# A change to a kernel

A Trainium2 kernel in Tile. Each change is traced through the code before it is run; then its result is given, and at the end why.

## The inputs

From the reference program:

~~~python
D_MODEL = 1024
BATCH = 1
SEQ = 512
DEPTH = 1
CHUNK = 64
EPS = 1e-6
D_A = D_MODEL
CONV_A = 3
D_B = D_MODEL
LRU_HEADS = 16
LRU_BW = D_B // LRU_HEADS
CONV_B = 4
LRU_C = 8.0
D_C = D_MODEL
RWKV_HEAD = 64
RWKV_HEADS = D_C // RWKV_HEAD
R_W = 64
R_A = 64
R_V = 32
R_G = 128
LNX_EPS = RWKV_HEAD * 1e-5
D_FF = 4 * D_MODEL
N_BRANCH = 3
COLS_A = 3 * D_A
COLS_B = 2 * D_B
COLS_GATE = N_BRANCH * D_MODEL
COLS_C = 3 * D_C + R_W + R_A + R_G
N_IN = COLS_A + COLS_B + COLS_GATE + COLS_C
DEPTH_2 = 2
GRID_W = 64
Q_BLOCK = 128
ROPE_THETA = 10000.0
MLA_HEADS = 8
MLA_Q_LORA = 512
MLA_KV_LORA = 256
MLA_NOPE = 64
MLA_ROPE = 32
MLA_V = 64
GQA_Q_HEADS = 8
GQA_KV_HEADS = 2
GQA_HEAD_DIM = 64
DIFF_HEADS = 8
DIFF_QK = 64
DIFF_V = 2 * DIFF_QK
REL_BUCKETS = 32
REL_MAX_DIST = 128
MOE_GROUPS = 4
MOE_EXPERTS_PER_GROUP = 8
MOE_EXPERTS = MOE_GROUPS * MOE_EXPERTS_PER_GROUP
MOE_TOP_K = 2
MOE_HIDDEN = 512
MOE_BLOCK = 128
AB_IN = sum(AB_SPLITS)
C_OUT = DIFF_HEADS * DIFF_V
def setup_inputs(seed=0):
    out = dict(first_inputs(seed))
    for name, value in second_inputs(seed + 1).items():
        if name != "x":
            out[name + "_2"] = value
    return out
def setup_inputs(seed=0):
    import zlib
    import numpy as np
    out = dict(_drawn_inputs(seed))
    spreads = {}
    factors = {'merge_b': 8.0,
     'lru_conv_b': 5.93,
     'lru_ba': 8.0,
     'lru_bi': 8.0,
     'rwkv_w2': 8.0,
     'rwkv_a0': 3.889,
     'rwkv_a2': 3.914,
     'rwkv_kk': 3.74,
     'rwkv_ka': 3.554,
     'rwkv_lnx_g': 3.142,
     'rwkv_lnx_b': 8.0,
     'norm_mix_2': 8.0,
     'norm_ffn_2': 4.076,
     'ab_q_a_norm_2': 8.0,
     'ab_w_qb_2': 3.135,
     'ab_kv_a_norm_2': 8.0,
     'ab_mla_qn_2': 8.0,
     'ab_mla_kn_2': 8.0,
     'ab_gqa_qn_2': 8.0,
     'ab_gqa_kn_2': 8.0,
     'c_qn_2': 8.0,
     'c_kn_2': 8.0,
     'c_lam_q1_2': 6.641,
     'c_lam_k1_2': 3.791,
     'c_lam_q2_2': 5.016,
     'c_lam_k2_2': 200.0,
     'c_subln_2': 8.0,
     'moe_b_group_2': 5.707,
     'moe_b_expert_2': 7.805}
    for name, (base, spread) in spreads.items():
        noise = np.random.default_rng([zlib.crc32(name.encode()), seed]).standard_normal(out[name].shape)
        drawn = base * np.exp(spread * noise) if base else spread * noise
        out[name] = __import__('jax').numpy.asarray(drawn.astype(out[name].dtype))
    for name, factor in factors.items():
        out[name] = (out[name] * factor).astype(out[name].dtype)
    return out
~~~

## The kernel

This version passes the check below. Parts that the changes do not touch are left out, as marked.

~~~python
import math
from contextlib import ExitStack
import numpy as np
import concourse.bass as bass
import concourse.tile as tile
from concourse import mybir
F32 = mybir.dt.float32
F32R = mybir.dt.float32r
I32 = mybir.dt.int32
AF = mybir.ActivationFunctionType
ALU = mybir.AluOpType
AX = mybir.AxisListType
PSUM = bass.MemoryType.PSUM
DRAM = bass.MemoryType.DRAM
P = 128
# ... lines 16 to 18 left out
L = 32
FIRST_ORDER = [(n[0], int(n[1])) for n in "a0 r0 r1 a1 r2 r3 a2 c0 c1 r4 r5 a3 a4 c2 c3 r6 r7 a5 c4 c5 a6 a7 c6 c7".split()]
NCH = T // L
# ... lines 22 to 35 left out
def lay_out_first(i):
# ... lines 37 to 52 left out
    for j in range(NJ):
        for o in (base, base + D, base + 2 * D, D, 2 * D, 0, 3 * D, 4 * D, 5 * D, 6 * D, 7 * D):
            order.append(np.arange(o + j * P, o + (j + 1) * P))
    win = np.stack([np.ascontiguousarray(w_in[:, o]).reshape(NJ, P, P).transpose(1, 0, 2).reshape(P, D) for o in order])
    bd = []
    for n in ("lru_wa", "lru_wi"):
# ... lines 59 to 63 left out
        bd.append(b)
# ... lines 65 to 74 left out
def shape_constants():
    ident = np.eye(P, dtype=np.float32)
# ... lines 77 to 79 left out
    s, t = np.meshgrid(np.arange(L), np.arange(L), indexing="ij")
    m = np.concatenate([(s < t), (s <= t)], axis=1).astype(np.float32)
    mask = np.tile(m, (4, 1))
    reset = np.zeros((P, NCH, L + 1), np.float32)
    reset[:, :, 0] = 1
    return dict(ident=ident, blk=blk, mask=mask, reset=reset.reshape(P, -1))
class Ctx:
    pass
def split3(nc, hi, lo, full, eng_lo=None):
    nc.scalar.activation(hi, full, AF.Copy)
# ... lines 90 to 94 left out
def row_squares(nc, K, ss, x, b, half, eng=None, junk=None):
# ... lines 96 to 100 left out
def inv_rms(nc, K, ss, b, n=D, eps=1e-6, scale=None):
# ... lines 102 to 107 left out
    nc.gpsimd.tensor_tensor(r, v, K.mhalf, op=ALU.pow)
    return r
def sums(K, name):
    return K.small.tile([P, 4, 2], F32, tag="ss" + name, name="ss" + name)
def weights(nc, K):
    while len(K.got) < 2 and K.plan:
# ... lines 114 to 124 left out
        K.got.append((wh, wl))
    return K.got.pop(0)
def plan(K, w, gate=None):
    K.plan += [(w[i], gate) for i in range(w.shape[0])]
def to_channels(nc, K, ps, xn, k):
    pt = ps.tile([P, T], F32, tag="mm", name="pt")
    for b in range(4):
        nc.tensor.transpose(pt[:, b * P:(b + 1) * P], xn[:, b, k * P:(k + 1) * P], K.ident)
    return pt
def channels(nc, K, ps, xn, gain, shift=None):
    for k in range(NJ):
        pt = to_channels(nc, K, ps, xn, k)
        if shift is None:
            nc.scalar.activation(K.hh[:, k], pt, AF.Copy, scale=gain(k))
# ... lines 139 to 144 left out
def first_block(tc, K, d, stage=9, dbg=None):
# ... lines 146 to 149 left out
    pool2 = lambda name, bufs=1, **k: es2.enter_context(tc.tile_pool(name=name, bufs=bufs, **k))
    cst = pool2("cst1")
    ps = pool2("ps1", 3, space=PSUM)
    psx = pool2("psx1", 2, space=PSUM)
# ... lines 154 to 165 left out
    mask = load([P, 2 * L], d["mask"], "mask", eng=nc.scalar)
    reset = load([P, NCH * (L + 1)], d["reset"], "reset", eng=nc.scalar)
    ident = K.ident
# ... lines 169 to 179 left out
    rk = pool2("rk", 4)
# ... lines 181 to 224 left out
    nc.vector.scalar_tensor_tensor(cen, blk, -1.0 / 64, ident, op0=ALU.mult, op1=ALU.add)
# ... lines 226 to 228 left out
    K.plan, K.got = [(d["win"][i], None) for i in order], []
# ... lines 230 to 248 left out
    def side(g, wait=0):
        sides.append([g, wait])
    def shift(out, src, mu, om):
        nc.scalar.activation(out, src, AF.Copy, scale=om)
# ... lines 253 to 262 left out
    NB = 2
    vz = [cst.tile([P, NCH, NB, 64], F32, name=f"vz{i}") for i in range(2)]
# ... lines 265 to 274 left out
    def head_sums(sq, w, c, op):
        a = psx.tile([P, 4, 2], F32, tag="x", name="hsum")
# ... lines 277 to 280 left out
        nc.gpsimd.tensor_tensor(r, r, K.mhalf.unsqueeze(1).to_broadcast([P, 4, 2]), op=ALU.pow)
# ... lines 282 to 284 left out
    def head_turn(rb):
        o = psx.tile([P, T], F32, tag="x", name="hrb")
        for b in range(4):
            nc.tensor.transpose(o[:, b * P:(b + 1) * P], rb[:, b * P:(b + 1) * P], ident)
        return o
    def rkv(j, st):
        jj = j % NB
# ... lines 292 to 297 left out
        z = psx.tile([P, T], F32, tag="x", name="z")
# ... lines 299 to 302 left out
        az = psx.tile([P, T], F32, tag="x", name="az")
        nc.tensor.matmul(az, w2a2[64:], xwa[64:], start=True, stop=True, tile_position=(64, 0))
        ta = wtile("ta")
        nc.scalar.activation(ta, az, AF.Tanh, scale=0.5, bias=DV("hrwkv_a0", j))
        mixed("k", 1)
        ks = t_["k"]
        sq = wtile("sq")
        nc.scalar.activation(sq, ks, AF.Square, scale=V("rwkv_kk", j))
        wc = rk.tile([P, NCH, L + 1], F32, tag="wc", name="wc", bufs=1)
        wi = rk.tile([P, NCH, L + 1], F32, tag="wi", name="wi", bufs=1)
        f2 = lambda t: t.rearrange("p c l -> p (c l)")
        y3 = th.rearrange("p (c l) -> p c l", l=L)
        q = wc[:, :, 1:]
        nc.gpsimd.memset(wc[:, :, 0:1], 0.0)
        nc.gpsimd.tensor_scalar(th, th, -0.5 * EC, -0.5 * EC, op0=ALU.mult, op1=ALU.add)
        nc.vector.scalar_tensor_tensor(q, y3, EXPC[4] / EXPC[5], y3, op0=ALU.add, op1=ALU.mult)
        for n in (3, 2, 1, 0):
            nc.vector.scalar_tensor_tensor(q, q, EXPC[n] / EXPC[5], y3, op0=ALU.add, op1=ALU.mult)
        nc.vector.tensor_scalar(q, q, EXPC[5], 1.0, op0=ALU.mult, op1=ALU.add)
        mixed("r", 0)
        rs = t_["r"]
        rb = head_sums(sq, blk2, 1e-24, ALU.max)
        nc.vector.tensor_tensor_scan(f2(wc), f2(wc), reset, 0.0, op0=ALU.mult, op1=ALU.add)
        nc.vector.reciprocal(wi, wc)
        nc.gpsimd.tensor_copy(st["wl"][:, jj], wc[:, :, L:L + 1].rearrange("p c l -> p (c l)"))
        kp = wtile("kp")
        nc.gpsimd.tensor_scalar(kp, ta, DV("hrwkv_ka", j), DV("1rwkv_ka", j), op0=ALU.mult, op1=ALU.add)
        nc.vector.tensor_tensor(kp, kp, ks, op=ALU.mult)
        nc.gpsimd.tensor_scalar(ta, ta, 0.5, 0.5, op0=ALU.mult, op1=ALU.add)
        mixed("v", 2)
        vs = t_["v"]
        def rest():
            rn = head_turn(rb)
            kk = ks
            nc.vector.scalar_tensor_tensor(kk, ks, V("rwkv_kk", j), rn, op0=ALU.mult, op1=ALU.mult)
            c3 = lambda t: t.rearrange("p (c l) -> p c l", l=L)
            ar = rk.tile([P, NCH, 2, L], F32, tag="ar", name="ar")
            bk = rk.tile([P, NCH, 2, L], F32, tag="bk", name="bk", bufs=1)
            nc.vector.scalar_tensor_tensor(ar[:, :, 0], c3(kk), -1.0, wc[:, :, 0:L], op0=ALU.mult, op1=ALU.mult)
            nc.gpsimd.tensor_tensor(ar[:, :, 1], c3(rs), wc[:, :, 1:], op=ALU.mult)
            nc.vector.tensor_tensor(kk, kk, ta, op=ALU.mult)
            nc.vector.tensor_tensor(bk[:, :, 0], c3(kk), wi[:, :, 1:], op=ALU.mult)
            nc.gpsimd.tensor_tensor(bk[:, :, 1], c3(kp), wi[:, :, 1:], op=ALU.mult)
            nc.vector.scalar_tensor_tensor(kp, kp, V("rwkv_rk", j), rs, op0=ALU.mult, op1=ALU.mult)
            yield 4
            bo = psx.tile([P, T], F32, tag="x", name="bo")
            nc.tensor.matmul(bo, blk, kp, start=True, stop=True)
            bv = rk.tile([P, T], F32, tag="bv", name="bv")
            nc.vector.tensor_tensor(bv, bo, vs, op=ALU.mult)
            MT = rk.tile([P, NCH, 2 * L], F32, tag="MT", name="MT")
            BK = rk.tile([P, NCH, 64], F32, tag="BK", name="BK")
            for hb in range(2):
                if hb:
                    yield
                pm = psx.tile([P, 8, 2 * L], F32, tag="x", name="pm")
                for c8 in range(8):
                    if c8 == 4:
                        yield
                    c = hb * 8 + c8
                    for h in range(2):
                        q = slice(64 * h, 64 * h + 64)
                        nc.tensor.matmul(pm[q, c8], bk[q, c].rearrange("p a l -> p (a l)"),
                                         ar[q, c].rearrange("p a l -> p (a l)"), start=True, stop=True,
                                         tile_position=(64 * h, 64 * h))
                nc.vector.tensor_tensor(MT[:, hb * 8:hb * 8 + 8], pm, mask.unsqueeze(1).to_broadcast([P, 8, 2 * L]), op=ALU.mult)
            for h in range(2):
                q = slice(64 * h, 64 * h + L)
                nc.sync.dma_start(st["ad"][jj, h].rearrange("c s t -> s c t"), MT[q, :, 0:L])
            yield
            for hb in range(2):
                if hb:
                    yield
                pb = psx.tile([P, 8, 64], F32, tag="x", name="pb")
                for c8 in range(8):
                    if c8 == 4:
                        yield
                    c = hb * 8 + c8
                    for h in range(2):
                        q = slice(64 * h, 64 * h + 64)
                        nc.tensor.matmul(pb[q, c8], bk[q, c].rearrange("p a l -> p (a l)"), ident[q, q], start=True, stop=True,
                                         tile_position=(64 * h, 64 * h))
                nc.scalar.activation(BK[:, hb * 8:hb * 8 + 8], pb, AF.Copy)
            yield
            for hb in range(2):
                if hb:
                    yield
                pb = psx.tile([P, 8, 64], F32, tag="x", name="pvt")
                for c8 in range(8):
                    if c8 == 4:
                        yield
                    c = hb * 8 + c8
                    for h in range(2):
                        q = slice(64 * h, 64 * h + 64)
                        o = slice(64 * h + 32, 64 * h + 64)
                        nc.tensor.matmul(pb[o, c8], vs[q, c * L:(c + 1) * L], cen[q, q], start=True, stop=True,
                                         tile_position=(64 * h, 64 * h + 32))
                for h in range(2):
# ... lines 400 to 432 stand in the diff
            st["BK"].append(BK)
            st["bv"].append(bv)
        def then():
            yield from rest()
            if jj == NB - 1:
                side(batch(j // NB))
        side(then())
    def solve(st):
        n = NB * 2 * NCH
        at = tp.tile([n, L, L], F32, tag="at", name="at", bufs=1)
        xt = tp.tile([n, L, L], F32, tag="xt", name="xt", bufs=1)
        tm = tp.tile([n, L * L // 4 + 16], F32, tag="tm", name="tm", bufs=1)
        nc.sync.dma_start(at, st["ad"].rearrange("j h c s t -> (j h c) s t"))
        nc.gpsimd.memset(xt, 0.0)
        nc.gpsimd.memset(xt.rearrange("p s t -> p (s t)")[:, 0:L * L:L + 1], 1.0)
        for t in range(L - 1, 0, -1):
            w = L - t
            m = tm[:, :t * w].rearrange("p (s c) -> p s c", c=w)
            nc.vector.tensor_tensor(m, at[:, 0:t, t:t + 1].to_broadcast([n, t, w]),
                                    xt[:, t:t + 1, t:].to_broadcast([n, t, w]), op=ALU.mult)
# ... lines 453 to 494 stand in the diff
        ys = [psx.tile([P, T], F32, tag="y", name="y") for _ in range(NB)]
        heads = [(jj, h, slice(64 * h, 64 * h + 64)) for jj in range(NB) for h in range(2)]
        for c in range(NCH):
            uv = Vz[:, c]
            if c:
                for jj, h, q in heads:
                    nc.tensor.matmul(psr[64 * h:64 * h + 32, 0, jj], st["MT"][jj][q, c, 0:L], u0[q, jj], start=True, stop=True,
                                     tile_position=(64 * h, 64 * h))
                uv = tp.tile([P, NB, 64], F32, tag="uv", name="uv")
                nc.vector.tensor_tensor(uv, psr[:, 0], Vz[:, c], op=ALU.add)
            if c < NCH - 1:
                for jj, h, q in heads:
                    nc.tensor.matmul(psr[q, 1, jj], st["BK"][jj][q, c], uv[q, jj], start=True, stop=True,
                                     tile_position=(64 * h, 64 * h))
                un = tp.tile([P, NB, 64], F32, tag="un", name="un")
                wl = st["wl"][:, :, c:c + 1].to_broadcast([P, NB, 64])
                if c:
                    nc.vector.tensor_tensor(un, psr[:, 1], u0, op=ALU.add)
                    nc.vector.tensor_tensor(un, un, wl, op=ALU.mult)
                else:
                    nc.vector.tensor_tensor(un, psr[:, 1], wl, op=ALU.mult)
            for jj, h, q in heads:
                oo = ys[jj][q, c * L:(c + 1) * L]
                if c:
                    nc.tensor.matmul(oo, u0[q, jj], st["ar"][jj][q, c, 1], start=True, stop=False, tile_position=(64 * h, 64 * h))
                nc.tensor.matmul(oo, uv[q, jj], st["MT"][jj][q, c, L:], start=c == 0, stop=True, tile_position=(64 * h, 64 * h))
            u0 = un
        return ys
    gc, m_d = {}, set()
    def rwkv_out(j, st, y):
        ysb = wtile("ysb")
        nc.scalar.activation(ysb, y, AF.Copy)
        sq = wtile("sq")
        nc.scalar.activation(sq, ysb, AF.Square)
        yield 2
        rb = head_sums(sq, blk2m, 64 * 1e-5, ALU.add)
        yield 4
        rn = head_turn(rb)
        nc.vector.tensor_tensor(ysb, ysb, rn, op=ALU.mult)
        nc.gpsimd.tensor_scalar(ysb, ysb, V("rwkv_lnx_g", j), V("rwkv_lnx_b", j), op0=ALU.mult, op1=ALU.add)
        nc.gpsimd.tensor_tensor(ysb, ysb, st["bv"][j % NB], op=ALU.add)
        gg = psx.tile([P, T], F32, tag="x", name="gg")
        nc.tensor.matmul(gg, wpart(d["g2"][:, j * P:(j + 1) * P], "g2"), xg, start=True, stop=True)
        nc.vector.tensor_tensor(ysb, ysb, gg, op=ALU.mult)
        yield
        while j not in m_d:
            yield
        m_ = reload_m(j)
        while j not in gc:
            yield
        nc.vector.scalar_tensor_tensor(ysb, gc.pop(j), 1.0, ysb, op0=ALU.add, op1=ALU.mult)
        nc.gpsimd.tensor_tensor(m_, m_, ysb, op=ALU.add)
        m_t[j] = m_
        if j < NJ - 2:
            nc.sync.dma_start(dm[j], m_)
    dm = K.dram.tile([NJ, P, T], F32, name="dm")
    def reload_m(j):
        m_ = wtile("m")
        nc.sync.dma_start(m_, dm[j])
# ... lines 554 to 558 left out
    def lru(j, u, r_):
        lru_w = tp.tile([P, 2, P], F32, tag="lruw", name="lruw")
        nc.scalar.dma_start(lru_w, d["lru_w"][:, :, j])
        ga = psx.tile([P, T], F32, tag="x", name="ga")
# ... lines 563 to 565 left out
        gi = psx.tile([P, T], F32, tag="x", name="gi")
# ... lines 567 to 572 left out
        for _ in range(3):
# ... lines 574 to 580 left out
        hb = r_["hb"] = wtile("hb")
        nc.vector.tensor_tensor_scan(hb, aa, u, 0.0, op0=ALU.mult, op1=ALU.add)
        yield
    def abg(j):
# ... lines 585 to 587 left out
        nc.scalar.activation(cs, o, AF.Copy)
# ... lines 589 to 600 left out
        nc.gpsimd.memset(xb[:, 0:3], 0.0)
        nc.scalar.activation(xb[:, 3:], o, AF.Copy)
        u = wtile("u")
        nc.gpsimd.tensor_scalar(u, xb[:, 3:], V("cb3", j), V("lru_conv_b", j), op0=ALU.mult, op1=ALU.add)
        for t in range(3):
            nc.vector.scalar_tensor_tensor(u, xb[:, t:t + T], V(f"cb{t}", j), u, op0=ALU.mult, op1=ALU.add)
        r_ = {}
        side(lru(j, u, r_), 3)
        o = dense(i0 + 4, "gb")
        g2_ = wtile("gb2")
        nc.scalar.activation(g2_, o, AF.Square)
        nc.gpsimd.tensor_scalar(g2_, g2_, math.sqrt(2 / math.pi) * 0.044715, math.sqrt(2 / math.pi), op0=ALU.mult, op1=ALU.add)
        nc.vector.tensor_tensor(g2_, g2_, o, op=ALU.mult)
        nc.scalar.activation(g2_, g2_, AF.Tanh)
        nc.vector.scalar_tensor_tensor(g2_, g2_, 1.0, o, op0=ALU.add, op1=ALU.mult)
        hb = r_["hb"]
        nc.gpsimd.tensor_tensor(hb, hb, g2_, op=ALU.mult)
        t = gate(dense(i0 + 5, "ga"), j, "a")
        m_ = wtile("m")
        nc.vector.scalar_tensor_tensor(m_, t, 1.0, ya, op0=ALU.add, op1=ALU.mult)
        if dbg and "qa" in dbg:
            nc.sync.dma_start(dbg["qa"][j], m_)
        t = gate(dense(i0 + 6, "gb"), j, "b")
        nc.vector.scalar_tensor_tensor(hb, t, 1.0, hb, op0=ALU.add, op1=ALU.mult)
        if dbg and "qb" in dbg:
            nc.sync.dma_start(dbg["qb"][j], hb)
        nc.gpsimd.tensor_tensor(m_, m_, hb, op=ALU.add)
        nc.sync.dma_start(dm[j], m_)
        m_d.add(j)
    def new_state(b):
# ... lines 631 to 637 stand in the diff
        solve(st)
        yield 24
        yield from apply_solved(st)
        yield
        ys = chain(st)
        yield 28
        for j in range(NB):
            side(rwkv_out(NB * b + j, st, ys[j]))
            yield 4
    for kind, j in FIRST_ORDER:
        if kind == "r":
            if j % NB == 0:
                sts[j // NB] = new_state(j // NB)
            rkv(j, sts[j // NB])
        elif kind == "a":
            abg(j)
        else:
            gc[j] = gate(dense(2 + 11 * j + 10, "gc"), j, "c")
        if (kind, j) == ("a", 1) and "c_oh" in d:
            bias_rows(tc, K, d, wtile, psx)
    while sides:
        step()
    for j in range(NJ - 2):
        m_t[j] = reload_m(j)
    if stage == 1:
        for j in range(NJ):
            nc.sync.dma_start(dbg["m"][j], m_t[j])
    for j in range(NJ):
        nc.scalar.activation(hh[:, j], m_t[j], AF.Copy, scale=0.5)
        nc.vector.scalar_tensor_tensor(hl[:, j], m_t[j], 0.5, hh[:, j].bitcast(F32), op0=ALU.mult, op1=ALU.subtract)
    es2.close()
    x = K.x = K.es.enter_context(tc.tile_pool(name="xp", bufs=1, reuse_waits="tile")).tile([P, 4, D], F32, name="x")
    K.tmp = K.es.enter_context(tc.tile_pool(name="tmp", bufs=2, reuse_waits="tile"))
    K.es_gm = ExitStack()
# ... lines 672 to 687 left out
    def tick():
        n_tick[0] += 1
        for _ in range(1 + n_tick[0] % 2):
# ... lines 691 to 694 left out
    def rows_product(w, n, lhs, first_row=0, accs=(psa, psa), done=None):
        for half in range(2):
            acc = [accs[half].tile([P, T], F32, tag="acc" if accs[half] is psa else "mm", name="acc") for _ in range(4)]
            for i in range(n // 2):
                wh, wl = weights(nc, K)
                tick()
                for b in range(4):
                    t = slice(b * P, (b + 1) * P)
                    for q in range(2):
                        ah, al = lhs(2 * i + q)
                        c = slice(q * T, (q + 1) * T)
# ... lines 706 to 731 left out
    def up(g):
        gh = gp.tile([P, G, T], F32R, tag="gh", name="gh")
        gl = gp.tile([P, G, T], F32R, tag="gl", name="gl")
        for q in range(G):
# ... lines 736 to 738 left out
            for k in range(NJ):
                c = slice(k * P, (k + 1) * P)
# ... lines 741 to 747 left out
    def final(b, half):
        c = slice(half * T, (half + 1) * T)
# ... lines 750 to 752 left out
        if half:
# ... lines 754 to 756 left out
            K.r1.append(r1)
    K.r1 = []
# ... lines 759 to 762 left out
    for g in range(4):
        nxt = up(g + 1) if g < 3 else None
        if g == 3:
            for _ in side:
# ... lines 767 to 784 left out
def second_constants():
    t = np.arange(T)
    mc, ms = _rope(t, 32)
    rc, rs = _rope(t // 64, 32)
    cc, cs = _rope(t % 64, 32)
    return dict(rope_m=np.ascontiguousarray(np.stack([_tok(mc), _tok(ms)], 1)),
                rope_g=np.ascontiguousarray(np.stack([_tok(np.stack([rc, cc], 1)), _tok(np.stack([rs, cs], 1))], 1)))
# ... lines 792 to 800 left out
    one = np.ones(32, np.float32)
# ... lines 802 to 819 left out
def ada(tc, K, d, tp, ps):
# ... lines 821 to 829 left out
    K.norms = K.cg.tile([P, 4 * NJ], F32, name="norms")
    nc.scalar.dma_start(K.norms, d["norms"])
    ones = K.ones
    K.mod = []
    for l in range(2):
        mod = K.cg.tile([P, 6, NJ], F32, name=f"mod{l}")
        for q in range(6):
            acc = tp.tile([P, D], F32, tag="adac", name="adac", bufs=2)
            for k in range(NJ):
                yield
# ... lines 840 to 849 left out
        K.mod.append(mod)
# ... lines 851 to 855 left out
def row_half(nc, K, o, out, col, h):
    for k in range(4):
        nc.tensor.matmul(o[:, k * P:(k + 1) * P], col[:, 4 * h + k:4 * h + k + 1].to_broadcast([P, P]), K.ident, start=True, stop=True)
    nc.scalar.activation(out[:, h * T:(h + 1) * T], o, AF.Copy)
def row_of(nc, K, ps, out, col):
    for h in range(2):
        row_half(nc, K, ps.tile([P, T], F32, tag="mm", name="rowp"), out, col, h)
def open_wp(tc, K, l):
    K.es_wp = ExitStack()
    K.wp = K.es_wp.enter_context(tc.tile_pool(name=f"wp{l}", bufs=2, side="right", reuse_waits="tile"))
# ... lines 866 to 891 left out
def tok_product(nc, K, psa, n, kper, nk, lhs):
    acc = [psa.tile([P, T], F32, tag="acc", name="acc")[:, :n] for _ in range(4)]
    for i in range(nk // kper):
        wh, wl = weights(nc, K)
        for b in range(4):
            t = slice(b * P, (b + 1) * P)
            for q in range(kper):
                k = i * kper + q
                ah, al = lhs(k)
                c = slice(q * n, (q + 1) * n)
# ... lines 902 to 907 left out
    nc.gpsimd.tensor_tensor(out, out, K.mhalf.to_broadcast(list(out.shape)), op=ALU.pow)
def residual(nc, K, psa, x, lhs, ss, between):
    for half in range(2):
        c = slice(half * T, (half + 1) * T)
# ... lines 912 to 917 left out
def scores(nc, S, qT, kT, rows, t):
    kw = dict(tile_position=(rows.start, 0)) if rows.stop - rows.start <= 64 else {}
# ... lines 920 to 922 left out
def pipeline(n, stages):
    last = max(lag for lag, _ in stages)
# ... lines 925 to 928 left out
def attention_ab(tc, K, d, dbg=None):
# ... lines 930 to 949 left out
    for b, a in enumerate(tok_product(nc, K, psa, 512, 2, NJ, hlhs)):
        nc.scalar.activation(gq[:, b, 0:8].rearrange("p h e -> p (h e)"), a, AF.Copy)
    for b, a in enumerate(tok_product(nc, K, psa, 256, 4, NJ, hlhs)):
        nc.scalar.activation(gq[:, b, 8:12].rearrange("p (h q) e -> p h q e", q=2),
                             a[:, :128].rearrange("p (h e) -> p h e", e=64).unsqueeze(2).to_broadcast([P, 2, 2, 64]), AF.Copy)
        nc.scalar.activation(vg[:, b].rearrange("p h e -> p (h e)"), a[:, 128:], AF.Copy)
# ... lines 956 to 984 left out
    st = qk.tile([P, 2, 4], F32, name="st")
    sr = qk.tile([P, 2, 4], F32, name="sr")
    for b, a in enumerate(tok_product(nc, K, psa, 512, 2, NJ, hlhs)):
        nc.scalar.activation(cq[:, b], a, AF.Copy)
        nc.scalar.activation(K.junk, cq[:, b], AF.Square, accum_out=st[:, 0, b:b + 1])
    for b, a in enumerate(tok_product(nc, K, psa, 288, 2, NJ, hlhs)):
        nc.scalar.activation(ckv[:, b], a, AF.Copy)
# ... lines 992 to 997 left out
    for k in range(6):
        src = cq[:, :, k * P:(k + 1) * P] if k < 4 else ckv[:, :, (k - 4) * P:(k - 3) * P]
        pt = ps.tile([P, T], F32, tag="mm", name="pt")
        for b in range(4):
            nc.tensor.transpose(pt[:, b * P:(b + 1) * P], src[:, b], K.ident)
        nc.scalar.activation(cth[:, k], pt, AF.Copy, scale=lng[:, k:k + 1])
# ... lines 1004 to 1011 left out
    for i in range(2):
        for b, a in enumerate(tok_product(nc, K, psa, 384, 2, 4, clhs)):
            nc.scalar.activation(mq[:, b, 4 * i:4 * i + 4].rearrange("p h e -> p (h e)"), a, AF.Copy, scale=sr[:, 0, b:b + 1])
    for i in range(2):
        for b, a in enumerate(tok_product(nc, K, psa, 512, 2, 2, vlhs)):
            a4 = a.rearrange("p (h e) -> p h e", e=128)
            nc.scalar.activation(mq[:, b, 8 + 4 * i:12 + 4 * i, 0:64], a4[:, :, :64], AF.Copy, scale=sr[:, 1, b:b + 1])
            nc.scalar.activation(va[:, b, 4 * i:4 * i + 4], a4[:, :, 64:], AF.Copy, scale=sr[:, 1, b:b + 1])
# ... lines 1020 to 1029 left out
    def heads_T(src, n, tag, scale):
        pt = pst.tile([P, T], F32, tag="t", name="ht")
        for b in range(4):
            nc.tensor.transpose(pt[:n, b * P:(b + 1) * P], src[:, b], K.ident)
        h = qt.tile([P, T], F32R, tag=tag + "h", name=tag + "h")
        lo = qt.tile([P, T], F32R, tag=tag + "l", name=tag + "l")
        nc.scalar.activation(h[:n], pt[:n], AF.Copy, scale=scale)
# ... lines 1037 to 1064 left out
    def soft(n):
        u, b = n // 4, n % 4
        S = pss.tile([P, T], F32, tag="S", name="S")
        scores(nc, S, qTs[u], kTs[u], slice(64 * (u % 2), 64 * (u % 2) + 64) if u < 8 else slice(0, 96), slice(b * P, (b + 1) * P))
# ... lines 1069 to 1075 left out
    def turn(n):
# ... lines 1077 to 1079 left out
        pt = pst.tile([P, 4, P], F32, tag="t", name="prT")
        for k in range(4):
            nc.tensor.transpose(pt[:, k], prs[n][:, k * P:(k + 1) * P], K.ident)
        if b % 2:
            nc.scalar.activation(PTs[u][:, :, b * P:(b + 1) * P], pt, AF.Copy)
        else:
            nc.vector.tensor_copy(PTs[u][:, :, b * P:(b + 1) * P], pt)
    def values(n):
# ... lines 1088 to 1091 left out
        for k in range(4):
            for i in range(2):
                v = vg[:, k, j // 2] if j < 4 else va[:, k, 2 * (j - 4) + i]
                nc.tensor.matmul(o[64 * i:64 * i + 64], v, PTs[2 * j + i][:, k], start=k == 0, stop=k == 3, tile_position=(0, 64 * i))
        j = (j + 4) % 8
        nc.scalar.activation(K.hh[:, j], o, AF.Copy)
# ... lines 1098 to 1107 left out
    K.es_gr = ExitStack()
    K.grow = K.es_gr.enter_context(tc.tile_pool(name=f"gr{l}", bufs=1, side="right", reuse_waits="tile")).tile([P, D], F32, name="grow")
# ... lines 1110 to 1112 left out
        K.ss = sums(K, "x")
# ... lines 1114 to 1127 left out
def lay_out_moe(i):
# ... lines 1129 to 1131 left out
    for l in range(2):
        w = np.concatenate([g("moe_w_group")[l], g("moe_w_expert")[l].transpose(1, 0, 2).reshape(D, NE)], 1)
        w = np.concatenate([w, np.zeros((D, 28), w.dtype)], 1)
        wr.append(w.reshape(NJ, P, 64).transpose(1, 0, 2))
        br.append(np.concatenate([g("moe_b_group")[l], g("moe_b_expert")[l].reshape(NE)]))
# ... lines 1137 to 1140 left out
    K.es_moe, K.es_ew = ExitStack(), ExitStack()
    K.cm = cm = K.es_moe.enter_context(tc.tile_pool(name=f"cm{l}", bufs=1, reuse_waits="tile"))
    K.ew = K.es_ew.enter_context(tc.tile_pool(name=f"ew{l}", bufs=K.new, reuse_waits="tile"))
# ... lines 1144 to 1147 left out
    K.moe = (load([P, P], d["mo_tri"], "tri"), load([P, 256 + 16 + 8 + 5 * NE], d["mo_c"], "mc"),
             load([P, NJ, 64], d["mo_wr"][l], "wr"), load([P, 36], d["mo_br"][l:l + 1].to_broadcast([P, 36]), "br"))
def router_weights(nc, K, l, psa):
# ... lines 1151 to 1161 left out
    V.tensor_tensor(sel, K.ident[:, 0:36], K.ident[:, 64:100], op=ALU.add)
    K.router = gain, shift, wr, sel
def moe(tc, K, d, l, dbg=None):
# ... lines 1165 to 1187 left out
    pl = pu.tile([P, T], F32, tag="u0", name="pl")
    for k in range(NJ):
        pt = px.tile([P, T], F32, tag="x", name="pt")
        for b in range(4):
            nc.tensor.transpose(pt[:, b * P:(b + 1) * P], x[:, b, k * P:(k + 1) * P], K.ident)
        hT = t1.tile([P, T], F32, tag="hT", name="hT", bufs=3)
        if k % 2:
            S_.activation(hT, pt, AF.Copy)
        else:
            V.tensor_copy(hT, pt)
        z = slice(64 * (k % 2), 64 * (k % 2) + 64)
        nc.tensor.matmul(pl[z], wg[:, k], hT, start=k < 2, stop=k >= NJ - 2, tile_position=(0, z.start))
    lt = t1.tile([P, T], F32, name="lt")
    S_.activation(lt, pl, AF.Copy)
# ... lines 1202 to 1205 left out
    for b in range(4):
        for h in range(2):
            c = slice(h * T, (h + 1) * T)
# ... lines 1209 to 1260 left out
    def gather(g):
# ... lines 1262 to 1271 left out
        for k2 in range(4):
            o = px.tile([P, 2, 256], F32, tag="x", name="xg")
            for i in range(2):
                c = slice((2 * k2 + i) * P, (2 * k2 + i + 1) * P)
# ... lines 1276 to 1299 left out
    def turn(n, src, q, dst):
        o = px.tile([P, T], F32, tag="c", name="rowt")
        for b in range(4):
            nc.tensor.matmul(o[:, b * P:(b + 1) * P], src[:, q, b:b + 1].to_broadcast([P, P]), K.ident, start=True, stop=True)
        if n % 2:
            S_.activation(dst, o, AF.Copy)
# ... lines 1306 to 1312 left out
        row_half(nc, K, px.tile([P, T], F32, tag="c", name="rowp"), g2b, K.mod[l][:, 5], h)
# ... lines 1314 to 1350 left out
    def pair(q, xe):
# ... lines 1352 to 1357 left out
        ys = [wk.tile([P, T], F32, tag="y", name="y") for _ in range(2)]
# ... lines 1359 to 1368 left out
        for i in range(4):
            ws = [load_e(d["moe_w_up"][l, e], i) for e in es2]
            for kk in range(2):
                k = 2 * i + kk
                for h in range(2):
                    for z in range(2):
                        s = slice(64 * z, 64 * z + 64)
                        nc.tensor.matmul(o[h][s], xe[:, k, c0 + 64 * z:c0 + 64 * z + 64], ws[z][:, kk, h * T:(h + 1) * T],
                                         start=k == 0, stop=k == NJ - 1, tile_position=(0, 64 * z))
        S_.activation(sl, o[0], AF.Silu)
        V.scalar_tensor_tensor(sl, o[1], gs1[:, 0:1], sl, op0=ALU.mult, op1=ALU.mult)
        pt = px.tile([P, 4, P], F32, tag="x", name="aT")
        for k in range(4):
            nc.tensor.transpose(pt[:, k], sl[:, k * P:(k + 1) * P], K.ident)
        S_.activation(aT, pt, AF.Copy)
        o = [pd.tile([P, T], F32, tag=f"d{h}", name=f"d{h}") for h in range(2)]
        for i in range(2):
            ws = [load_e(d["moe_w_down"][l, e], i) for e in es2]
            for kk in range(2):
                k = 2 * i + kk
                for h in range(2):
                    for z in range(2):
                        s = slice(64 * z, 64 * z + 64)
                        nc.tensor.matmul(o[h][s], aT[:, k, s], ws[z][:, kk, h * T:(h + 1) * T],
                                         start=k == 0, stop=k == 3, tile_position=(0, 64 * z))
# ... lines 1394 to 1398 left out
    def combine(GT, yh, yl):
        for h in range(2):
            for b in range(4):
# ... lines 1402 to 1405 left out
                c = slice(h * T, (h + 1) * T)
# ... lines 1407 to 1422 left out
def gather_more(nc, K, og, iota, hhv, hlv, modulate, xo, new_gm, new_tmp, new_xr, new_ps):
# ... lines 1424 to 1429 left out
    for h in range(2):
# ... lines 1431 to 1435 left out
        S_.activation(xr, o[:64], AF.Copy)
        o = new_ps().rearrange("p (c e) -> p c e", e=P)[:, :, :64]
        for c in range(4):
            nc.tensor.transpose(o[:, c], xr[:, c * P:(c + 1) * P], K.ident[:64, :64])
        for c in range(4):
            modulate(V if h else S_, xo[:, 4 * h + c], o[:, c], 4 * h + c)
def overflow(tc, K, d, l, k_):
# ... lines 1443 to 1459 left out
    with tc.For_i(0, nb, 1) as it:
        with tc.tile_pool(name=f"ow{l}", bufs=6, reuse_waits="tile") as ow, \
# ... lines 1462 to 1480 left out
            for i in range(4):
                w = load_e(d["moe_w_up"], i)
                for kk in range(2):
                    k = 2 * i + kk
                    for a in range(2):
                        for z in range(2):
                            nc.tensor.matmul(u[a][64 * z:64 * z + 64], xe[:, k], w[:, kk, a * T + z * 256:a * T + z * 256 + 256],
                                             start=k == 0, stop=k == NJ - 1, tile_position=(0, 64 * z))
# ... lines 1489 to 1492 left out
            for c in range(2):
                nc.tensor.transpose(pt[:, c], sl[:, c * P:(c + 1) * P], K.ident)
            aT = wk.tile([P, 2, P], F32, name="aT")
            S_.activation(aT, pt, AF.Copy)
            y = pq.tile([P, T], F32, tag="y", name="y")
            for i in range(2):
                w = load_e(d["moe_w_down"], i)
                for kk in range(2):
                    for z in range(2):
                        nc.tensor.matmul(y[64 * z:64 * z + 64], aT[:, kk, 64 * i:64 * i + 64], w[:, kk, z * T:(z + 1) * T],
                                         start=i == 0 and kk == 0, stop=i == 1 and kk == 1, tile_position=(0, 64 * z))
# ... lines 1504 to 1506 left out
            for h in range(2):
                q = slice(64 * h, 64 * h + 64)
                V.tensor_tensor(ys[q], y[q], g2b[q, h * T:(h + 1) * T], op=ALU.mult)
            split3(nc, yh, yl, ys)
            for b in range(4):
                for h in range(2):
                    q = slice(64 * h, 64 * h + 64)
                    o = ps.tile([P, T], F32, tag="c", name="cb", bufs=3)
                    t = GT[q, b * P:(b + 1) * P]
                    nc.tensor.matmul(o, t, yh[q], start=True, stop=False, tile_position=(64 * h, 0))
                    nc.tensor.matmul(o, t, yl[q], start=False, stop=True, tile_position=(64 * h, 0))
                    c = slice(h * T, (h + 1) * T)
# ... lines 1519 to 1548 left out
def bias_rows(tc, K, d, wtile, ps):
    nc = tc.nc
    drf = K.dram.tile([8, NR], F32, name="drf")
    K.drb = K.dram.tile([8, P, NR], F32, name="drb")
    rb = wtile("rb_")
    nc.sync.dma_start(rb[:32, :8], d["rel_bias"])
    for h in range(2):
        c = slice(h * T, (h + 1) * T)
# ... lines 1557 to 1559 left out
        nc.tensor.matmul(o[:8], rb[:32, :8], oh[:32], start=True, stop=True, tile_position=(0, 0))
# ... lines 1561 to 1579 left out
    K.cc = gains, sub, nlam
def mixer_c(tc, K, d, dbg=None):
# ... lines 1582 to 1611 left out
    for gi in range(2):
        for wi, nm in ((0 + gi, "q"), (2 + gi, "k"), (4 + gi, "v")):
            t = qk.tile([P, 4, 512], F32, name=f"c{nm}{gi}")
            for b, a in enumerate(tok_product(nc, K, psa, T, 2, NJ, hlhs)):
                if b % 2 or nm != "v":
                    S_.activation(t[:, b], a, AF.Copy)
# ... lines 1618 to 1627 left out
                later.append((t[:, b].rearrange("p (h e) -> p h e", e=64), rr))
# ... lines 1629 to 1640 left out
    def heads_T(src, tag, g):
        pt = pst.tile([P, T], F32, tag="t", name="ht")
        for b in range(4):
            nc.tensor.transpose(pt[:, b * P:(b + 1) * P], src[:, b], K.ident)
        h = qt.tile([P, T], F32R, tag=tag + "h", name=tag + "h")
        lo = qt.tile([P, T], F32R, tag=tag + "l", name=tag + "l")
        S_.activation(h, pt, AF.Copy, scale=g)
        V.scalar_tensor_tensor(lo, pt, g, h.bitcast(F32), op0=ALU.mult, op1=ALU.subtract)
        return h, lo
    st = {}
    def prepare(h):
        gi = h // 4
        e = slice(h % 4 * 128, h % 4 * 128 + 128)
# ... lines 1654 to 1660 left out
        nc.sync.dma_start(c.Tb, bass.AP(tensor=src.tensor, offset=src.offset + 127, ap=[[NR - 1, P], [1, 896]]))
        c.rs = K.small.tile([P, 4, 2], F32, tag="rs", name="rs", bufs=3)
# ... lines 1663 to 1668 left out
    def soft(n):
        c, b = st[n // 4], n % 4
        t = slice(b * P, (b + 1) * P)
        pr = []
        sm = K.small.tile([P, 2], F32, tag="sm", name="sm", bufs=4)
        for s in range(2):
            S = pss.tile([P, T], F32, tag="S", name="S")
            scores(nc, S, c.qT, c.kT, slice(64 * s, 64 * s + 64), t)
# ... lines 1677 to 1681 left out
            pr.append(p)
        V.reciprocal(c.rs[:, b], sm)
        rho = K.small.tile([P, 1], F32, tag="rho", name="rho", bufs=4)
        V.scalar_tensor_tensor(rho, c.rs[:, b, 1:2], sm[:, 0:1], nlam, op0=ALU.mult, op1=ALU.mult)
        c.A[b] = pp.tile([P, T], F32, tag="A", name="A", bufs=3)
        V.scalar_tensor_tensor(c.A[b], pr[1], rho, pr[0], op0=ALU.mult, op1=ALU.add)
    def turn(n):
# ... lines 1689 to 1691 left out
        pt = pst.tile([P, 4, P], F32, tag="t", name="prT")
        for k in range(4):
            nc.tensor.transpose(pt[:, k], c.A[b][:, k * P:(k + 1) * P], K.ident)
        S_.activation(c.PT[:, :, b * P:(b + 1) * P], pt, AF.Copy)
    def values(n):
# ... lines 1697 to 1706 left out
        S_.activation(c.on, o, AF.Copy)
        for b in range(4):
            S_.activation(sq[:, b * P:(b + 1) * P], c.on[:, b], AF.Square, scale=c.rs[:, b, 0:1], accum_out=ss[:, b:b + 1])
        rr = K.small.tile([P, 4], F32, tag="orr", name="orr")
        pow_rows(nc, K, ss, 128, 1e-6, rr)
        V.tensor_tensor(rr, rr, c.rs[:, :, 0], op=ALU.mult)
        G_.tensor_tensor(c.on, c.on, rr.unsqueeze(2).to_broadcast([P, 4, P]), op=ALU.mult)
    def finish(n):
# ... lines 1715 to 1717 left out
        pt = pst.tile([P, T], F32, tag="t", name="oT")
        for b in range(4):
            nc.tensor.transpose(pt[:, b * P:(b + 1) * P], st[h].on[:, b], K.ident)
        S_.activation(K.hh[:, h], pt, AF.Copy, scale=sub)
# ... lines 1722 to 1733 left out
def program(tc, d, out):
    nc = tc.nc
    with ExitStack() as es:
        K = Ctx()
        K.es = es
        pool = lambda n, b, **k: es.enter_context(tc.tile_pool(name=n, bufs=b, **k))
        K.cg = cg = pool("cg", 1)
        K.small = pool("sm", 2)
        K.dram = pool("dr", 1, space=DRAM)
        K.nt = 13
        K.ident = cg.tile([P, P], F32, name="ident")
        nc.scalar.dma_start(K.ident, d["ident"])
        K.mhalf = cg.tile([P, 1], F32, name="mhalf")
        nc.gpsimd.memset(K.mhalf, -0.5)
        K.ones = cg.tile([P, P], F32, name="ones")
        nc.gpsimd.memset(K.ones, 1.0)
        hp = pool("hp", 1)
        K.hh = hp.tile([P, NJ, T], F32R, name="hh")
        K.hl = hp.tile([P, NJ, T], F32R, name="hl")
        K.junk = cg.tile([P, T], mybir.dt.bfloat16, name="junk")
        K.d = d
        K.new = 10
# ... lines 1756 to 1773 left out
~~~

## The check

Each version is built for the chip and then run in the instruction-level simulator with its race detector on. The run must end, and the outputs must be finite and agree with the reference within bounds. A version can fail by a data race, a semaphore race, a deadlock, NaN or inf, wrong values, a read of memory that it has not written, or a refusal by the build. The simulator fills memory that was never written with NaN and refuses most reads of bytes that still belong to an earlier tile. Tile gives a tile its slot at its first write; tiles of one tag take their slots in the order in which the code first writes them, while other ready work may be reordered; a deadlock over slots is found when the kernel is built. The race detector takes semaphore waits and drains, with what follows from them, as order. Queue order serves between TensorE's matmuls and transposes, except in the row-tile case below; on another engine it does not order a compute instruction's write after an earlier compute instruction's read, whatever the distance. It also counts as data races, when nothing orders them, two engines on one PSUM bank and 32-partition quadrant, reads included; two matmuls from different row tiles of one tiling mode into one bank and quadrant; and two Pool instructions in which different Q7 cores both read or both write the same 16 partitions, the cores being counted from each operand's start partition. A wait on an engine's compute instruction covers its earlier compute instructions. Most reads of SBUF or PSUM bytes last written under another tensor's name are refused, padding included.

## Change 1, to the kernel above

~~~diff
--- before.py
+++ after.py
@@ -400,33 +400,26 @@
                     o = slice(64 * h + 32, 64 * h + 64)
                     nc.scalar.activation(st["vz"][o, hb * 8:hb * 8 + 8, jj], pb[o], AF.Copy)
             yield
-            AM = rk.tile([P, NCH // 2, 64], F32, tag="AM", name="AM", bufs=2)
-            pb = psx.tile([P, 8, 64], F32, tag="x", name="pam")
-            for c in range(NCH):
-                if c and c % 4 == 0:
-                    yield
-                for h in range(2):
-                    q = slice(64 * h, 64 * h + 64)
-                    o = slice(64 * h + 32 * (c % 2), 64 * h + 32 * (c % 2) + 32)
-                    nc.tensor.matmul(pb[o, c // 2], ar[q, c, 0], ident[q, q], start=True, stop=True, tile_position=(64 * h, o.start))
+            AM = rk.tile([P, 4, P], F32, tag="AM", name="AM", bufs=2)
+            pb = psx.tile([P, 4, P], F32, tag="x", name="pam")
+            for g in range(4):
+                nc.tensor.transpose(pb[:, g], ar[:, 4 * g:4 * g + 4, 0], ident)
             nc.scalar.activation(AM, pb, AF.Copy)
             yield
-            for hb in range(2):
-                if hb:
+            MV = rk.tile([P, 2, 4, 64], F32, tag="MV", name="MV", bufs=2)
+            pb = [psx.tile([P, 4, 64], F32, tag="x", name="pmv") for _ in range(2)]
+            for g in range(4):
+                if g == 2:
                     yield
-                pb = psx.tile([P, 8, 64], F32, tag="x", name="pmv")
-                for c8 in range(8):
-                    if c8 == 4:
-                        yield
-                    c = hb * 8 + c8
+                for c4 in range(4):
+                    c = 4 * g + c4
                     for h in range(2):
-                        o = slice(64 * h, 64 * h + 32)
                         o2 = slice(64 * h + 32, 64 * h + 64)
-                        nc.tensor.matmul(pb[o, c8], MT[o2, c, 0:L], st["vz"][o2, c, jj], start=True, stop=True,
-                                         tile_position=(64 * h + 32, 64 * h))
-                for h in range(2):
-                    o = slice(64 * h, 64 * h + 32)
-                    nc.scalar.activation(st["vz"][o, hb * 8:hb * 8 + 8, jj], pb[o], AF.Copy)
+                        nc.tensor.matmul(pb[h][32 * c4:32 * c4 + 32, g], MT[o2, c, 0:L], st["vz"][o2, c, jj], start=True, stop=True,
+                                         tile_position=(64 * h + 32, 32 * c4))
+            nc.scalar.activation(MV[:, 0], pb[0], AF.Copy)
+            nc.vector.tensor_copy(MV[:, 1], pb[1])
+            st["MV"].append(MV)
             st["AM"].append(AM)
             st["ar"].append(ar)
             st["MT"].append(MT)
@@ -453,42 +446,42 @@
             nc.vector.tensor_tensor(xt[:, 0:t, t:], xt[:, 0:t, t:], m, op=ALU.add)
         nc.sync.dma_start(st["td"].rearrange("j h c s t -> (j h c) s t"), xt)
         for jj in range(NB):
-            TT = rk.tile([P, NCH, L], F32, tag="TT", name="TT", bufs=2)
+            TT = rk.tile([P, 2, 4, L], F32, tag="TT", name="TT", bufs=2)
             for h in range(2):
-                for i in range(2):
-                    nc.sync.dma_start(TT[64 * h + L * i:64 * h + L * i + L], st["td"][jj, h].rearrange("c s t -> s c t"))
+                nc.sync.dma_start(TT[:, h], st["td"][jj, h].rearrange("(g c) s t -> (c s) g t", c=4))
             st["TT"].append(TT)
     def apply_solved(st):
         for jj in range(NB):
             if jj:
                 yield
-            TT = st["TT"][jj]
-            AM, MT = st["AM"][jj], st["MT"][jj]
+            TT, AM, MV, MT = (st[n][jj] for n in ("TT", "AM", "MV", "MT"))
             pt = [psx.tile([P, NCH // 2, L], F32, tag="x", name="pta") for _ in range(2)]
-            for c in range(NCH):
-                if c and c % 4 == 0:
+            for c4 in range(4):
+                if c4 == 2:
                     yield
-                for h in range(2):
-                    q = slice(64 * h, 64 * h + 64)
-                    o = slice(64 * h + 32 * (c % 2), 64 * h + 32 * (c % 2) + 32)
-                    nc.tensor.matmul(pt[c % 2][q, c // 2], AM[o, c // 2], TT[o, c], start=True, stop=True, tile_position=(o.start, 64 * h))
+                r = slice(32 * c4, 32 * c4 + 32)
+                for g in range(4):
+                    for h in range(2):
+                        q = slice(64 * h, 64 * h + 64)
+                        nc.tensor.matmul(pt[c4 % 2][q, 2 * g + c4 // 2], AM[r, g, q], TT[r, h, g], start=True, stop=True,
+                                         tile_position=(32 * c4, 64 * h))
             for i in range(2):
                 nc.vector.tensor_copy(MT[:, i:NCH:2, 0:L], pt[i])
             yield
-            for hb in range(2):
-                if hb:
+            pt = [psx.tile([P, NCH // 2, 64], F32, tag="x", name="ptm") for _ in range(2)]
+            for c4 in range(4):
+                if c4 == 2:
                     yield
-                pt = psx.tile([P, 8, 64], F32, tag="x", name="ptm")
-                for c8 in range(8):
-                    if c8 == 4:
-                        yield
-                    c = hb * 8 + c8
+                r = slice(32 * c4, 32 * c4 + 32)
+                for g in range(4):
                     for h in range(2):
                         o = slice(64 * h, 64 * h + 32)
-                        nc.tensor.matmul(pt[o, c8], TT[o, c], st["vz"][o, c, jj], start=True, stop=True, tile_position=(64 * h, 64 * h))
+                        nc.tensor.matmul(pt[c4 % 2][o, 2 * g + c4 // 2], TT[r, h, g], MV[r, h, g], start=True, stop=True,
+                                         tile_position=(32 * c4, 64 * h))
+            for i in range(2):
                 for h in range(2):
                     o = slice(64 * h, 64 * h + 32)
-                    nc.scalar.activation(st["vz"][o, hb * 8:hb * 8 + 8, jj], pt[o], AF.Copy)
+                    nc.scalar.activation(st["vz"][o, i:NCH:2, jj], pt[i][o], AF.Copy)
     def chain(st):
         Vz = st["vz"]
         u0 = None
@@ -631,7 +624,7 @@
         return dict(wl=rk.tile([P, NB, NCH], F32, tag="wl", name="wl", bufs=2), vz=vz[b % 2],
                     ad=drp.tile([NB, 2, NCH, L, L], F32, tag="ad", name="ad"),
                     td=drp.tile([NB, 2, NCH, L, L], F32, tag="td", name="td"),
-                    ar=[], MT=[], BK=[], bv=[], AM=[], TT=[])
+                    ar=[], MT=[], BK=[], bv=[], AM=[], TT=[], MV=[])
     sts = {}
     def batch(b):
         st = sts[b]
~~~

### Trace

**Step 1. The hunks, in order.**
- Hunk 1a: `AM` goes from `[P, NCH // 2, 64]` to `[P, 4, P]`. `pam` (tag "x") is now filled by four full transposes of `ar[:, 4 * g:4 * g + 4, 0]`.
- Hunk 1b: a new SBUF tile `MV` `[P, 2, 4, 64]`, bufs=2. Two `pmv` tiles of tag "x" live together, output quadrant chosen by c4. The result no longer goes into `st["vz"]`.
- Hunk 2a: `TT` becomes `[P, 2, 4, L]`, loaded by one DMA per head with partitions (c s).
- Hunk 2b: `apply_solved`: the `pta` matmuls read rows `32 * c4` and write `pt[c4 % 2]`. The `ptm` matmuls get two tiles with the same split, and copies into `vz` use stride 2.
- Hunk 3: `new_state` gains `MV=[]`.

**Step 2. `pam` transposes.** With T=512 and L=32, NCH=16. For g=0 the input is `ar[:, 0:4, 0]`, four runs of 32 at step 64, so 128 columns. The output `pb[:, 0]` is 128 x 128: partition 32*c4+s, column = channel. For g=3, chunks 12 to 15 fill columns 384 to 511, the end of the 2 KiB bank. Every write uses the full array, so no two row tiles are involved. Whether the transpose builder accepts a three-dimensional input is not printed; the element count agrees, and the partition comes from dim 0. `AM[32*c4+s, g, channel]` follows, fully written by one copy. Closed on the printed lines.

**Step 3. `pmv` matmuls.** Question: do two row tiles meet in one bank and quadrant? The row is `64 * h + 32` and the bank is `pb[h]`. Bank `pb[0]` sees only row tile 32 and `pb[1]` only row tile 96, for all c4 and g. Within a bank, c4 picks quadrant 32*c4. First trip g=0, c4=0: `pb[0][0:32, 0]` from `MT[32:64, 0, 0:L]`. Middle trip g=2, c4=1: chunk 9, `pb[h][32:64, 2]`. Last trip g=3, c4=3: chunk 15, `pb[h][96:128, 3]`. Both operands start on partition 64h+32, which matches the tile position. Sixteen writes per bank cover all 128 partitions and all four columns of 64. No row tiles cross.

The copies use ScalarE on `pb[0]` and VectorE on `pb[1]`, separate tiles and so separate banks. `MV[:, 0]` and `MV[:, 1]` together write all of `MV`.

**Step 4. Slots.** `psx` has two "x" slots, and `pmv` now takes both. Both are first written at g=0, c4=0, before the yield at g=2. Another generator's "x" tile waits for a release, but the g=2 and g=3 matmuls need only `MT` and `vz`, already produced. They stay ready, so no cycle follows from this. For `MV` the last reader is `ptm`, slightly later than `AM`'s last reader `pta`. How `step()` spaces batches is in lines left out, so nothing is concluded from that window.

Space: `MV` adds 2 x 2 KiB and `TT` drops from 2 KiB to 1 KiB per buffer, so growth is 2 KiB per partition. The total cannot be formed from the printed lines.

**Step 5. `TT` load.** The source is `rearrange("(g c) s t -> (c s) g t", c=4)`. The strides are t=1, s=32, c=1024, g=4096. Since 32 s rows of step 32 make 1024, c and s merge into one dim of step 32, count 128. The destination `TT[:, h]` is 128 x 4 x 32, the same shape. For g=3, c=3 the chunk is 15. The two heads together write the whole tile. The index meaning holds: `TT[32*c4+s, h, g, t]` is chunk 4g+c4.

**Step 6. Values in `apply_solved`.** For `pta`, the slot is `2 * g + c4 // 2` in tile `c4 % 2`, and the copy `MT[:, i:NCH:2, 0:L]` sends slot k of tile i to chunk 2k+i = 4g+c4. At g=1, c4=3: tile 1, slot 3, chunk 7, which is right. `ptm` uses the same map with `vz[o, i:NCH:2, jj]`. `MV[r, h, g]` stands in for the old `vz` content with s on rows 32*c4. The lower half rows of each head in `vz` are written by the `ptm` copies before `chain` reads `Vz`. The arithmetic agrees.

**Step 7. Row tiles in `pta`.** Question: which row tiles write which bank and quadrants? The deciding line is `nc.tensor.matmul(pt[c4 % 2][q, 2 * g + c4 // 2], AM[r, g, q], TT[r, h, g], ... tile_position=(32 * c4, 64 * h))`.
- c4=0: row tile 0 into `pt[0]`, slots 0, 2, 4, 6, partitions 0 to 63 (h=0) and 64 to 127 (h=1).
- c4=1: row tile 32 into `pt[1]`, slots 0, 2, 4, 6.
- c4=2: row tile 64 into `pt[0]`, slots 1, 3, 5, 7, the same partitions.
- c4=3: row tile 96 into `pt[1]`, slots 1, 3, 5, 7.

So row tiles 0 and 64 both write `pt[0]` in all four quadrants, and row tiles 32 and 96 both write `pt[1]`. The tiling mode is one, 32 rows by 64 columns. The columns are disjoint, but the conflict is by bank and quadrant, not address.

The removed code had row `64 * h + 32 * (c % 2)` into `pt[c % 2][q]`: in `pt[0]`, row tile 0 wrote only partitions 0 to 63 and row tile 64 only 64 to 127. That separation is gone.

**Step 8. Is there an order between c4=0 and c4=2?** The Trainium skill's PSUM page says different row tiles may not access one bank at the same time, that software must synchronize them, and that the chip raises a collision or gives wrong sums. Its TensorE page describes matmuls in distinct row groups as running concurrently, so program order is no separation here. Tile gives two TensorE instructions queue order only, which does not serve across row tiles.

Between the c4=0 and c4=2 matmuls stand eight c4=1 matmuls and one `yield`. No copy from `pt[0]` comes between; the first reader is `nc.vector.tensor_copy(MT[:, i:NCH:2, 0:L], pt[i])`, after c4=3. What a yield admits is in lines left out, but nothing printed requires a wait in PE's stream that follows from the c4=0 matmuls finishing. From c4=1 to c4=3 there are only the c4=2 matmuls and that same yield. The suspicion stands.

**Step 9. `ptm`.** The same map applies with `pt[c4 % 2][o, 2 * g + c4 // 2]`: row tiles 0 and 64 share quadrants 0 and 2 of `pt[0]`, and 32 and 96 share those of `pt[1]`. The removed version wrote quadrant 64h only from row tile 64h. This is a second instance of the fault, over four pairs (jj) of tiles per two batches, for every batch.

**Step 10. Weighing.** Shapes, indices, `TT` strides and `MV` coverage agree, so wrong values from the algebra are not expected. The unseen risks are the transpose's input form and the slot spacing. The certain pattern is two row tiles of one mode in one PSUM bank and quadrant, in `pta` first and in `ptm` after it, repeated for each jj and batch. An incidental semaphore wait at the yield could order a pair, but would have to do so for every pair. The forecast is a data race, first met in `pta` of the first batch.

Verdict before the run: it fails with a data race (chance of passing: 8 in 100).

### Result

The version was refused by the build.

~~~text
AssertionError: matmul: the stationary operand (lhsT) lowers to [[1024, 128], [64, 4], [1, 32]], which must be a [K, M] pattern with exactly one free dimension (got 3 dims including the partition dim); slice or rearrange lhsT so its free dims merge (the compiler back end: "RHS AP can only have one free dimension")
  line 238, in dense: step()
  line 245, in step: n = next(e[0], -1)
  line 429, in then: yield from rest()
  line 406, in rest: nc.tensor.transpose(pb[:, g], ar[:, 4 * g:4 * g + 4, 0], ident)
~~~

## Trying a fix

The message refuses the `pam` transpose: its stationary operand `ar[:, 4 * g:4 * g + 4, 0]` lowers to 128 partitions of step 1024, four chunks of step 64, and 32 unit steps. Since `ar` holds two runs of 32 per chunk, 64 and 32 cannot merge into one free dimension. The changed transpose line set this off. A repair must load one chunk at a time; `ar[:, c, 0]` is contiguous and already gives 32 output rows. The other new stationary operands have one free dimension. Behind this refusal stands the sharing that steps 7 and 9 found: four row tiles in two banks. One PSUM tile per c4, copied out before its slot returns, cures it within two "x" slots.

~~~diff
--- before.py
+++ after.py
@@ -404,5 +404,7 @@
             pb = psx.tile([P, 4, P], F32, tag="x", name="pam")
             for g in range(4):
-                nc.tensor.transpose(pb[:, g], ar[:, 4 * g:4 * g + 4, 0], ident)
+                for c4 in range(4):
+                    nc.tensor.matmul(pb[32 * c4:32 * c4 + 32, g], ar[:, 4 * g + c4, 0], ident, start=True, stop=True,
+                                     tile_position=(0, 32 * c4))
             nc.scalar.activation(AM, pb, AF.Copy)
             yield
@@ -456,31 +458,29 @@
                 yield
             TT, AM, MV, MT = (st[n][jj] for n in ("TT", "AM", "MV", "MT"))
-            pt = [psx.tile([P, NCH // 2, L], F32, tag="x", name="pta") for _ in range(2)]
             for c4 in range(4):
                 if c4 == 2:
                     yield
                 r = slice(32 * c4, 32 * c4 + 32)
+                pt = psx.tile([P, 4, L], F32, tag="x", name="pta")
                 for g in range(4):
                     for h in range(2):
                         q = slice(64 * h, 64 * h + 64)
-                        nc.tensor.matmul(pt[c4 % 2][q, 2 * g + c4 // 2], AM[r, g, q], TT[r, h, g], start=True, stop=True,
+                        nc.tensor.matmul(pt[q, g], AM[r, g, q], TT[r, h, g], start=True, stop=True,
                                          tile_position=(32 * c4, 64 * h))
-            for i in range(2):
-                nc.vector.tensor_copy(MT[:, i:NCH:2, 0:L], pt[i])
+                nc.vector.tensor_copy(MT[:, c4:NCH:4, 0:L], pt)
             yield
-            pt = [psx.tile([P, NCH // 2, 64], F32, tag="x", name="ptm") for _ in range(2)]
             for c4 in range(4):
                 if c4 == 2:
                     yield
                 r = slice(32 * c4, 32 * c4 + 32)
+                pt = psx.tile([P, 4, 64], F32, tag="x", name="ptm")
                 for g in range(4):
                     for h in range(2):
                         o = slice(64 * h, 64 * h + 32)
-                        nc.tensor.matmul(pt[c4 % 2][o, 2 * g + c4 // 2], TT[r, h, g], MV[r, h, g], start=True, stop=True,
+                        nc.tensor.matmul(pt[o, g], TT[r, h, g], MV[r, h, g], start=True, stop=True,
                                          tile_position=(32 * c4, 64 * h))
-            for i in range(2):
                 for h in range(2):
                     o = slice(64 * h, 64 * h + 32)
-                    nc.scalar.activation(st["vz"][o, i:NCH:2, jj], pt[i][o], AF.Copy)
+                    nc.scalar.activation(st["vz"][o, c4:NCH:4, jj], pt[o], AF.Copy)
     def chain(st):
         Vz = st["vz"]
~~~

Each `pam` matmul now loads 32 contiguous columns over all 128 rows and writes quadrant c4. Every `pta` and `ptm` tile holds one row tile, and slot reuse waits for its copies; stride 4 sends slot g to chunk 4g+c4. The risks left are SBUF space, where `MV` and `TT` together add 2 KiB per partition, slot order around the two live `pmv` tiles, and the builder's view of a 128 by 32 array tile. A pass is likelier than not. Chance of passing: 75 in 100.

The patched version passed the check.

The run confirms that one chunk per stationary operand is accepted, and that the patched version passes the check; it was not run on a chip. The patch cures the refusal. Loading one chunk at a time is not the only repair, though the try says "must": four chunks copied first into a contiguous tile would also lower to one free dimension. The patch gives up the four full transposes for sixteen 32-column matmuls, and a third `pta` or `ptm` tile must wait for a slot. The `pam` repair was not tried without the separation in those two loops, so the race of steps 7 and 9 is neither shown nor disproved.

## Why change 1 failed

The input of a transpose is its stationary operand: the Trainium skill's TensorE page gives a transpose as `out = in.T @ identity`. That the stationary operand may have only one free dimension comes from the build's message. Before the change the `pam` matmuls obeyed this, since each loaded `ar[q, c, 0]`, a single run of L elements.

On a chip. The build refuses this version, so no program exists and nothing reaches a chip.

The trace in hindsight. Step 2 went wrong. It noted "four runs of 32 at step 64", wrote that acceptance of a three-dimensional input "is not printed; the element count agrees", and closed. An element count does not show that a pattern is legal for the operand. The `pm` matmul in the same function gave a hint: it flattens its stationary operand, `bk[q, c].rearrange("p a l -> p (a l)")`. Step 10 then named the input form only as an unseen risk and forecast a data race, though a build refusal comes before any race.

Steps 7 to 9 describe row tiles 0 and 64 sharing `pt[0]`, and 32 and 96 sharing `pt[1]`. The bank and quadrant arithmetic is right, but the build stopped earlier, so the detector never judged that pattern. The patched version removes the pattern: each c4 gets its own `pta` and `ptm` tile, written only by row tile `32 * c4`.

To carry over. When a matmul is replaced by a transpose, or its stationary operand is re-sliced, write out the operand's [step, count] pairs from the tile's declaration and check that the free dims merge into one. A matching element count does not settle it.
